# A change to a kernel

A Trainium2 kernel in raw Bass for eight cores. Each change is traced through the code before it is run; then its result is given, and at the end why.

## The inputs

From the reference program:

~~~python
D_MODEL = 2048
BATCH = 1
SEQ = 512
DEPTH = 2
DEC_BATCH = 8
DEC_SEQ = 4
PAST_LEN = 2048
PAGE_SIZE = 128
D_MIX = D_MODEL
HEAD_DIM = 64
D_ATT = D_MIX // 2
N_HEADS = D_ATT // HEAD_DIM
N_KV_HEADS = 4
GROUP = N_HEADS // N_KV_HEADS
D_KV = N_KV_HEADS * HEAD_DIM
WINDOW = 128
ROPE_THETA = 10000.0
D_POOL = D_MIX // 4
POOL_WINDOWS = (2, 4, 8, 16)
N_POOL_GROUPS = len(POOL_WINDOWS)
POOL_GROUP_DIM = D_POOL // N_POOL_GROUPS
POOL_HIST = max(POOL_WINDOWS) - 1
D_SGU = D_MIX - D_ATT - D_POOL
CHUNK = 128
N_SGU_HEADS = 4
SGU_HEAD_DIM = D_SGU // N_SGU_HEADS
SPLIT_SIZES = (D_ATT, D_KV, D_KV, D_ATT, D_POOL, D_POOL, D_SGU, D_SGU, D_SGU)
D_IN = sum(SPLIT_SIZES)
EPS = 1e-6
kernel_name = "hymba_swa_pool_sgu_step"
_drawn_inputs = setup_inputs
def setup_inputs(seed: int = 0) -> dict:
    key = jax.random.key(seed)
    ks = jax.random.split(key, 16)
    nrm = jax.random.normal
    win = min(WINDOW, PAST_LEN)
    return {
        "x_prompt": nrm(ks[0], (BATCH, SEQ, D_MODEL), jnp.float32),
        "x_sample": nrm(ks[1], (DEC_BATCH, DEC_SEQ, D_MODEL), jnp.float32),
        "cache_k": nrm(ks[2], (DEPTH, DEC_BATCH, win, N_KV_HEADS, HEAD_DIM), jnp.float32),
        "cache_v": nrm(ks[3], (DEPTH, DEC_BATCH, win, N_KV_HEADS, HEAD_DIM), jnp.float32),
        "state_pool": nrm(ks[4], (DEPTH, DEC_BATCH, POOL_HIST, D_POOL), jnp.float32),
        "w_in": nrm(ks[5], (DEPTH, D_MODEL, D_IN), jnp.float32) * D_MODEL ** -0.5,
        "w_out": nrm(ks[6], (DEPTH, D_MIX, D_MODEL), jnp.float32) * D_MIX ** -0.5,
        "norm_pre": 1.0 + 0.1 * nrm(ks[7], (DEPTH, D_MODEL), jnp.float32),
        "norm_post": 1.0 + 0.1 * nrm(ks[8], (DEPTH, D_MODEL), jnp.float32),
        "attn_sinks": 0.5 * nrm(ks[9], (DEPTH, N_HEADS), jnp.float32),
        "pool_w": nrm(ks[10], (DEPTH, N_POOL_GROUPS, POOL_GROUP_DIM, POOL_GROUP_DIM), jnp.float32) * POOL_GROUP_DIM ** -0.5,
        "pool_scale": 1.0 + 0.1 * nrm(ks[11], (DEPTH, D_POOL), jnp.float32),
        "sgu_ln_g": 1.0 + 0.1 * nrm(ks[12], (DEPTH, D_SGU), jnp.float32),
        "sgu_ln_b": 0.02 * nrm(ks[13], (DEPTH, D_SGU), jnp.float32),
        "sgu_w": nrm(ks[14], (DEPTH, N_SGU_HEADS, CHUNK, CHUNK), jnp.float32) * CHUNK ** -0.5,
        "sgu_b": 1.0 + 0.1 * nrm(ks[15], (DEPTH, N_SGU_HEADS, CHUNK), jnp.float32),
    }
def setup_inputs(seed=0):
    import zlib
    import numpy as np
    out = dict(_drawn_inputs(seed))
    spreads = {}
    factors = {'attn_sinks': 6.083, 'sgu_ln_b': 2.77}
    for name, (base, spread) in spreads.items():
        noise = np.random.default_rng([zlib.crc32(name.encode()), seed]).standard_normal(out[name].shape)
        drawn = base * np.exp(spread * noise) if base else spread * noise
        out[name] = __import__('jax').numpy.asarray(drawn.astype(out[name].dtype))
    for name, factor in factors.items():
        out[name] = (out[name] * factor).astype(out[name].dtype)
    return out
~~~

## The kernel

This version passes the check below. Parts that the changes do not touch are left out, as marked.

~~~python
from contextlib import ExitStack
import numpy as np
import concourse.bass as bass
from concourse import mybir
F32 = mybir.dt.float32
F32R = mybir.dt.float32r
ALU = mybir.AluOpType
ACT = mybir.ActivationFunctionType
AX_X = mybir.AxisListType.X
P = 128
CORES = 8
D = 2048
KT = D // P
DEPTH = 2
SEQ = 512
CB = SEQ // CORES
WIN = 128
HB = WIN // CB
DT = 4
# ... lines 20 to 30 left out
NCOL = SMP + DT
F = (WIN, 2 * WIN)
SLOTS = (HB + 1, 1)
JG = (0, HB)
NF = tuple(NCOL - f for f in F)
NFMAX = NF[0]
KEYS = WIN + CB
PADH = HIST + 1
EXT = tuple(PADH + s * CB + PADH + DT for s in SLOTS)
VS_LEAD, XB_LEAD = CB, PADH
NB = 56
KV0, VS0, Q0, XB0, U0, GB0, GC0, GA0, OUT0 = 0, 4, 8, 16, 20, 24, 28, 32, 40
COL = {VS0: 4096, Q0: 0, XB0: 2560, U0: 3584, GB0: 3072, GC0: 4608, GA0: 1536}
KV_COLS = (1280, 1408, 1024, 1152)
OUT_ORDER = list(range(8, 16)) + list(range(0, 8))
HK = KT // 2
RAW1, RAW2 = 5, 10
HS = (3, 5)
LEAD = (1, 2)
NZ = 4
A0, S0, PM0 = (16, 20), (16, 22), (24, 26)
# ... lines 52 to 65 stand in the diff
    return (n - Q0) // 4
def done_at(l, n):
    if not grouped(l, n):
        return n
    return n - n % 4 + 4 if GA0 <= n < OUT0 else n + 4
def unit_at(l, m, after):
    u, rest = divmod(m - after[l] - A0[l], UNIT_EVERY[l])
    return u if rest == 0 and 0 <= u < UNITS[l] else None
EVAC, GATE, GATED, MIXS = ([{} for _ in range(DEPTH)] for _ in range(4))
for _l in range(DEPTH):
    for _n in range(VS0, NB):
        if _n < OUT0 or not grouped(_l, _n):
            EVAC[_l].setdefault(done_at(_l, _n), []).append(_n)
        if GB0 <= _n < OUT0:
            _g = max(done_at(_l, _n) + 2 - _l, SILU_AT[_l] + (_n - GB0) // 2 if _n < GC0 else 0)
            GATE[_l].setdefault(max(done_at(_l, _n) + 1, SILU_AT[_l]), []).append(_n)
            GATED[_l].setdefault(min(_g, OUT0 + _l), []).append(_n)
            MIXS[_l].setdefault(min(_g + 1, OUT0 + _l), []).append(_n - GB0)
STEPS = [done_at(l, NB - 4) + 4 - 3 * l for l in range(DEPTH)]
SPLITS = [(l, n, hf) for l in range(DEPTH) for n in range(NB) for hf in range(2) if l == 0 or grouped(l, n)]
# ... lines 86 to 91 left out
HALVES = [(l, n, hf) for l in range(DEPTH) for n in range(VS0, NB) for hf in range(2)
          if (2 * (n % 4) + hf < 7 if grouped(l, n) else hf == 0)]
def side_plan(l):
    plan = {}
    def at(n, k, key):
        plan.setdefault((n, k), []).append(key)
    s = SLOTS[l]
    a0, s0 = A0[l], S0[l]
    at(*((VS0, 2), (KV0, 12))[l], ("xsum", 0))
    for i in range((s + HB + 1) // 2):
        at(VS0 + 1, 1, ("vt", i))
    for j in range(s):
        at(9 + j, 13, ("ln", j))
    at(12, 13, ("lns", 0))
    for u in range(UNITS[l]):
        at(a0 + u * UNIT_EVERY[l], -1, ("sc", u))
        at(a0 + u * UNIT_EVERY[l] + TURN_AT[l], 8 if u else 13, ("tp", u))
# ... lines 109 to 116 stand in the diff
        at(done_at(l, GC0 + h), 4, ("sg", h))
    if l < DEPTH - 1:
        at(NB - 1, KT, ("ysum", 0))
    else:
        for q in range(4):
            at(14 + 2 * q, 8, ("xt", q))
    return plan
def first_col(l, n):
    if n < VS0:
        return F[l] - WIN
    if VS0 <= n < Q0:
        return F[l] - VS_LEAD
    if XB0 <= n < U0:
# ... lines 130 to 133 left out
def duals(n):
    return sum(dual(0, i) for i in range(n + 1))
LANDS, BEFORE = {}, {}
_last, _uses = {}, {}
for _l in range(DEPTH):
    for _m in range(2 * NB):
        _slot = _m % (RAW1, RAW2)[_l]
        _at = (_l,) + divmod(_m, 2)
        LANDS[_at], BEFORE[_at] = (_slot, _uses.get(_slot, 0) + 1), _last.get(_slot)
        _last[_slot], _uses[_slot] = _at, _uses.get(_slot, 0) + 1
def side_bank(l, kind, i):
    return {"sc": i % 2, "vt": i, "tp": 2, "ss": (3 * i, i)[l], "spt": 2, "spv": 3, "pm": (i + 1 - l) % 2, "sg": i % 2}.get(kind, 3)
PLANS = [side_plan(l) for l in range(DEPTH)]
SIDE = {}
_turn = [0] * 4
for _l in range(DEPTH):
    for _n, _k in sorted(PLANS[_l]):
        for _key in PLANS[_l][(_n, _k)]:
            _b = side_bank(_l, *_key)
            SIDE[(_l,) + _key] = (_b, _turn[_b])
            _turn[_b] += 1
def program(nc, xt, w_units, cos_t, sin_t, mask_t, smask_t, inv_t, wmask_t, tri_t, ident_t, g_pre_t, g_post_t, g_row,
            kc, vc, kc_rows, vc_rows, state_t, sink_t, ssink_t, pool_w, pscale_t, ln_g, ln_b, wt_t, wts_t, bs_t,
            y_out, k_out, v_out, pool_out, vn_out, nk_s, nv_s):
    with ExitStack() as ctx:
# ... lines 159 to 164 left out
        mix = sb("mix", [P, KT, NFMAX])
        w = [sb(f"w{j}", [P, HK, P])[:, :, :] for j in range(RAW1)]
# ... lines 167 to 169 left out
        h = sb("h", [P, KT, NFMAX])
        with ExitStack() as groups:
            h2 = groups.enter_context(nc.sbuf_tensor("h2", [P, KT, 2, XB_LEAD + NF[1]], F32R))
        x_tok = h[0:NF[1], :, :].rearrange("p t n -> p (t n)")[:, 0:D]
        g_tok = sb("g_tok", [P, 2 * KT * (XB_LEAD + NF[1])])[0:NF[1], 0:D]
        for parts, n in ((w_hi, "w_hi"), (w_lo, "w_lo")):
            parts += [sb(f"{n}{j}", [P, HK, P], F32R) for j in range(HS[0], HS[1])]
        sb("layer1_rest", [P, 2 * KT * NCOL - KT * NFMAX - 2 * KT * (XB_LEAD + NF[1]) - 2 * (HS[1] - HS[0]) * HK * P])
        cos, sin, rms, acc = (sb(n, [P, NCOL]) for n in ("cos", "sin", "rms", "acc"))
        turn_t = sb("turn", [P, 2, NCOL])
        cosr, sinr = turn_t[:, 0, :], turn_t[:, 1, :]
        mask = sb("mask", [P, SLOTS[0], KEYS])
        smask = sb("smask", [NH, WIN + DT])
        inv = sb("inv", [P, 4, NFMAX])
        wmask = sb("wmask", [P, SLOTS[0], CB])
# ... lines 185 to 188 left out
        kct = sb("kct", [P, 2, WIN + DT])
# ... lines 190 to 193 left out
        wt, wts = sb("wt", [P, 4, SLOTS[0], CB]), sb("wts", [DT, 4, DT])
        bs = sb("bs", [P, 4, NFMAX])
        vz, krot = sb("vz", [P, 2, NCOL]), sb("krot", [P, 2, NCOL])
# ... lines 197 to 217 left out
        with ExitStack() as second:
            zt = second.enter_context(nc.sbuf_tensor("zt", [P, 4 * P], F32))
# ... lines 220 to 227 left out
        y_tok = [v_tok[0:NF[1], 2 * q:2 * q + 2, :].rearrange("p e n -> p (e n)") for q in range(3)] + [zt[0:NF[1], :]]
        y_junk = sq[0:NF[1], :, :].rearrange("p e n -> p (e n)")[:, 0:4 * P]
        y_sums, y_inv = sb("y_sums", [P, 4]), sb("y_inv", [P, 3])
        Z = [ctx.enter_context(nc.psum_tensor(f"z{j}", [P, 512], F32)) for j in range(NZ)]
        B = [ctx.enter_context(nc.psum_tensor(f"side{j}", [P, 512], F32)) for j in range(4)]
        x_in = [sem(f"x_in{q}") for q in range(len(XCHUNKS) - 1)]
        w_first, hi_first, lo_first = sem("w_first"), sem("hi_first"), sem("lo_first")
        w_landed = [sem(f"w_landed{j}") for j in range(RAW2)]
        tab_in, rot_in, ident_in, g_in, att_in, mix_in, out_done, y_done = (sem(n) for n in (
            "tab_in", "rot_in", "ident_in", "g_in", "att_in", "mix_in", "out_done", "y_done"))
        set_up, kv_used, half_used, z_ready, z_free, evac_done = (sem(n) for n in (
            "set_up", "kv_used", "half_used", "z_ready", "z_free", "evac_done"))
# ... lines 240 to 242 left out
        w_hi_ready, w_split, h_hi_ready, mix_hi_ready, mix_ready = (sem(n) for n in (
            "w_hi_ready", "w_split", "h_hi_ready", "mix_hi_ready", "mix_ready"))
        h_ready, sq_ready, acc_done, x_sum_done = sem("h_ready"), sem("sq_ready"), sem("acc_done"), sem("x_sum_done")
        yg_ready, upd_ready, x_ready, x_ready_v = sem("yg_ready"), sem("upd_ready"), sem("x_ready"), sem("x_ready_v")
        y_squared, y_total, y_rms, y_inv_ready, g_tok_in = (sem(n) for n in ("y_squared", "y_total", "y_rms", "y_inv_ready", "g_tok_in"))
        side_full = [sem(f"side_full{j}") for j in range(4)]
        side_free = [sem(f"side_free{j}") for j in range(4)]
        kv_raw, k_ready, kct_ready = sem("kv_raw"), sem("k_ready"), sem("kct_ready")
        max_ready, exp_ready, den_ready, norm_ready = (sem(n) for n in ("max_ready", "exp_ready", "den_ready", "norm_ready"))
        smax_ready, sexp_ready, sprob_ready = sem("smax_ready"), sem("sexp_ready"), sem("sprob_ready")
        wt_ready, pooled_ready = sem("wt_ready"), sem("pooled_ready")
        var_ready, std_ready, vn_ready = sem("var_ready"), sem("std_ready"), sem("vn_ready")
        silu_ready, gate_done = sem("silu_ready"), sem("gate_done")
# ... lines 256 to 267 left out
        class Sides:
# ... lines 269 to 272 left out
            def wait_free(self, *key):
                b, turn = SIDE[(self.l,) + key]
                if turn:
                    self.eng.wait_ge(side_free[b], turn)
            def wait_full(self, *key):
                b, turn = SIDE[(self.l,) + key]
                self.eng.wait_ge(side_full[b], turn + 1)
            def wait_read(self, *key):
                b, turn = SIDE[(self.l,) + key]
                self.eng.wait_ge(side_free[b], turn + 1)
            def filled(self, ins, *key):
                ins.then_inc(side_full[SIDE[(self.l,) + key][0]], 1)
            def freed(self, ins, *key):
                ins.then_inc(side_free[SIDE[(self.l,) + key][0]], 1)
        def gate_slot(l, n):
            return zr[:, n % GATES, 0:NF[l]]
        def gate_tile(n):
            return n - GA0 if n >= GA0 else n - GB0 + 8
        def evacuated(eng, l, n):
            if n in (2, 3):
                eng.wait_ge(k_ready, l * 2 + n - 1)
            else:
                eng.wait_ge(evac_done, l * (NB - 2) + (n + 1 if n < 2 else n - 1))
        def projected(eng, l, n):
            eng.wait_ge(z_ready, l * NB + (n - n % 4 + 4 if grouped(l, n) else n + 1))
# ... lines 298 to 304 left out
        def used(eng, l, n, hf):
            if n < VS0 and 2 * n + hf < 2 * VS0 - 1:
                eng.wait_ge(kv_used, l * (2 * VS0 - 1) + 2 * n + hf + 1)
            elif n < VS0:
                eng.wait_ge(z_ready, l * NB + VS0)
            elif (l, n, hf) in HALVES:
                eng.wait_ge(half_used, HALVES.index((l, n, hf)) + 1)
            elif grouped(l, n):
                eng.wait_ge(group_done, group(n) + 1)
            else:
                eng.wait_ge(z_ready, l * NB + n + 1)
        def low_ready(eng, at):
            eng.wait_ge(w_split, SPLITS.index(at) + 1)
        def mixed(l, i, part):
            if l:
                return mix2[:, i, part, :]
            if i < HK:
                return hs[:, 2 * i:2 * i + 2, part, 0:NFMAX // 2]
            return mix_late[:, i - HK, part, :]
        def mixer(l, i):
            t = mixes[l][:, OUT_ORDER[i], 0:NF[l]]
            return t.rearrange("p (a n) -> p a n", a=2) if l == 0 and i < HK else t
        def group_bank(n):
            return Z[group(n) % 2] if n < OUT0 else Z[group(n) - group(OUT0)]
# ... lines 329 to 331 left out
        def x_square(t):
            return sq_flat[:, t % 3 * NF[0]:(t % 3 + 1) * NF[0]]
        def y_at(n):
            return mix[:, n, 0:NF[0]]
        @block.sync
        def _(sp):
            def load_tables():
                for dst, src in ((mask[:, :, :], mask_t), (smask[:, :], smask_t), (wmask[:, :, :], wmask_t), (tri[:, :], tri_t),
                                 (inv[:, :, :].rearrange("p g n -> p (g n)"), inv_t.rearrange("g n -> (g n)").partition_broadcast(P)),
                                 (g_post[:, :], g_post_t)):
                    sp.dma_start(dst, src).then_inc(tab_in, 16)
            def load_turn():
                sp.dma_start(cos[:, :], cos_t).then_inc(rot_in, 16)
                sp.dma_start(sin[:, :], sin_t).then_inc(rot_in, 16)
                sp.dma_start(ident[:, :], ident_t).then_inc(ident_in, 16)
            def load_attention(l):
                for dst, src in ((kct[:, :, 0:WIN], kc[l]), (cv[:, :], vc[l]), (sink[:, :, :], sink_t[l]), (ssink[:, :], ssink_t[l])):
                    sp.dma_start(dst, src).then_inc(att_in, 16)
            def load_pooling(l):
                c0 = EXT[l] - DT - HIST
                for dst, src in ((ext[l][:, :, c0:c0 + HIST], state_t[l]),
# ... lines 353 to 364 stand in the diff
                slot, _ = LANDS[(l, n, hf)]
                before = BEFORE[(l, n, hf)]
                if before in SPLITS:
                    low_ready(sp, before)
                elif before:
                    used(sp, *before)
                elif slot >= RAW2 - 2:
                    sp.wait_ge(x_ready, KT)
                src = w_units[l, n, :, hf * HK * P:(hf + 1) * HK * P].rearrange("p (t c) -> p t c", c=P)
                if (l, n, hf) == (0, 0, 0):
# ... lines 375 to 400 stand in the diff
                        load_attention(0)
                    if l == 0 and n == VS0 + 2:
                        load_pooling(0)
                        load_spatial(0)
# ... lines 405 to 423 stand in the diff
                            sp.dma_start(g_tok[r0:r1, :], g_row.partition_broadcast(r1 - r0)).then_inc(g_tok_in, 16)
                    for hf in range(2):
                        m = 2 * n + hf
                        c = m + (m > 0)
# ... lines 428 to 439 stand in the diff
            for l in range(DEPTH):
                side = Sides(pe, l)
                s, f, nf, ub = SLOTS[l], F[l], NF[l], UBASE[l]
                kv0 = f - WIN
                def turn(out, src):
                    return pe.transpose(out, src, ident[0:src.shape[0], 0:src.shape[0]])
                def keep_warm(count):
                    for _ in range(count):
                        pe.matmul(B[2][:, 0:CB], ones[:, :], ones[:, 0:CB], start=True, stop=True)
                def xsum(_):
                    if l == 0:
                        pe.wait_ge(acc_done, KT - 1)
# ... lines 452 to 454 left out
                def x_turn(q):
                    pe.wait_ge(x_ready, (DEPTH - 1) * KT)
                    for j in range(4):
                        mm = turn(side.bank("xt", q)[0:nf, j * P:(j + 1) * P], x[:, 4 * q + j, f:NCOL])
                    return mm
                def ysum(_):
                    pe.wait_ge(acc_done, (l + 1) * ADDS)
                    pe.matmul(side.bank("ysum", 0)[:, 0:nf], ones[:, :], acc[:, 0:nf], start=True, stop=False)
# ... lines 463 to 465 left out
                    return pe.matmul(side.bank("ysum", 0)[:, 0:nf], ones[:, :], sq[:, (KT - 1) % 2, 0:nf], start=False, stop=True)
                def v_turn(i):
# ... lines 468 to 471 left out
                    for e in (2 * i, 2 * i + 1):
# ... lines 473 to 479 left out
                        for t in range(2):
                            mm = turn(o[0:size, (e % 2) * 256 + t * P:(e % 2) * 256 + (t + 1) * P], vz[:, t, c0:c0 + size])
                    return mm
                def scores(u):
                    g, j = divmod(u, s)
# ... lines 485 to 487 left out
                    for hp in range(2):
                        mm = pe.matmul(side.bank("sc", u)[:, hp * KEYS:(hp + 1) * KEYS],
                                       q_rot[p0:p0 + HD, g // 2, j, 2 * hp:2 * hp + 2, :].rearrange("p e q -> p (e q)"),
                                       krot[p0:p0 + HD, g // 2, kv0 + j * CB:kv0 + j * CB + KEYS], start=True, stop=True)
                    return mm
                def turn_probs(u):
                    pe.wait_ge(norm_ready, ub + u + 1)
                    o = side.bank("tp", u)
                    for hp in range(2):
                        turn(o[:, hp * P:(hp + 1) * P], prob[:, u % 2, hp, 0:P])
                        mm = turn(o[0:CB, 256 + hp * P:256 + (hp + 1) * P], prob[:, u % 2, hp, P:KEYS])
                    return mm
                def values(u):
                    g, j = divmod(u, s)
# ... lines 502 to 507 left out
                def sample_scores(i):
                    evacuated(pe, l, XB0 - 1)
                    pe.wait_ge(att_in, 16 * NATT * (l + 1))
                    pe.wait_ge(kct_ready, l + 1)
                    for t in range(2):
                        mm = pe.matmul(side.bank("ss", i)[0:NH, t * (WIN + DT):(t + 1) * (WIN + DT)],
                                       q_smp[i * HD:(i + 1) * HD, t, :, :].rearrange("p e t -> p (e t)"), kct[i * HD:(i + 1) * HD, t, :], start=True, stop=True)
                    return mm
                def sample_turn(_):
                    pe.wait_ge(sprob_ready, l + 1)
                    o = side.bank("spt", 0)
# ... lines 519 to 522 left out
                def sample_values(_):
                    side.wait_read("spt", 0)
# ... lines 525 to 531 left out
                def pool_mix(g):
                    pe.wait_ge(pooled_ready, l * 4 + g + 1)
                    pe.wait_ge(mix_in, 16 * NMIX * (l + 1))
# ... lines 535 to 544 left out
                def spatial(hh):
                    pe.wait_ge(vn_ready, sum(SLOTS[:l + 1]) + l + 1)
# ... lines 547 to 553 left out
                def side_jobs(n, k):
                    for key in PLANS[l].get((n, k), ()):
                        side.wait_free(*key)
# ... lines 557 to 584 left out
                def group_turn(q):
# ... lines 586 to 589 left out
                    for j in range(4):
                        turn(turned(n + j), zt[0:c, j * P:(j + 1) * P]).then_inc(z_ready, 1)
# ... lines 592 to 667 left out
        def _(act):
# ... lines 669 to 671 left out
            def split(l, n, hf):
                if (l, n, hf) not in SPLITS:
                    return
                slot, use = LANDS[(l, n, hf)]
                c = 0
                if (l, n, hf) == (0, 0, 0):
                    act.wait_ge(w_first, 16)
                    c = VS0
                    act.activation(w_hi[0][:, 0:c, :], w[slot][:, 0:c, :], ACT.Copy).then_inc(hi_first, 1)
                act.wait_ge(w_landed[slot], 16 * use)
                if SHARER[(l, n, hf)]:
                    used(act, *SHARER[(l, n, hf)])
                act.activation(w_hi[WHERE[(l, n, hf)]][:, c:HK, :], w[slot][:, c:HK, :], ACT.Copy).then_inc(w_hi_ready, 1)
# ... lines 685 to 691 left out
            def split_mixer(l, i):
                act.wait_ge(gate_done, l * KT + i + 1)
                act.activation(mixed(l, i, 0), mixer(l, i), ACT.Copy).then_inc(mix_hi_ready, 1)
            for l in range(DEPTH):
                side = Sides(act, l)
                s, f, nf, ub = SLOTS[l], F[l], NF[l], UBASE[l]
                kv0 = f - WIN
                def root(key, dst, src):
                    side.wait_full(key, 0)
# ... lines 701 to 706 left out
                def exps(u):
                    act.wait_ge(max_ready, ub + u + 1)
# ... lines 709 to 717 left out
                def swap_query(n):
                    act.wait_ge(z_free, duals(n))
                    for q in range(4):
                        a, b = q * 32, (q ^ 1) * 32
                        act.activation(zz[a:a + 32, 1, 0:nf], zz[b:b + 32, 0, 0:nf], ACT.Copy).then_inc(q_swapped, 1)
                def swap_key(t):
# ... lines 724 to 726 left out
                    for q in range(4):
                        a, b = q * 32, (q ^ 1) * 32
                        act.activation(ksw[a:a + 32, t, kv0:NCOL], krot[b:b + 32, t, kv0:NCOL], ACT.Copy).then_inc(k_swapped, 1)
                def attended(u):
                    g, j = divmod(u, s)
# ... lines 732 to 753 left out
                def sample_probs_out():
                    side.wait_full("spt", 0)
                    o = side.bank("spt", 0)
                    act.activation(pst[:, 0, :], o[:, 0:NKV * NH], ACT.Copy)
                    side.freed(act.activation(pst[0:DT, 1, :], o[0:DT, NKV * NH:2 * NKV * NH], ACT.Copy), "spt", 0)
                def sample_attended():
                    side.wait_full("spv", 0)
                    for e in range(2):
                        o = side.bank("spv", 0)[0:HD, 0:NKV * NH].rearrange("p (i e t) -> p i e t", e=2, t=DT)[:, :, e, :]
                        ins = act.activation(mixes[l][e * HD:(e + 1) * HD, 0:8, nf - DT:nf], o, ACT.Copy)
                    side.freed(ins, "spv", 0)
# ... lines 765 to 767 left out
                for t in range(KT):
                    gain = g_pre[:, l * KT + t:l * KT + t + 1]
                    if l == 0:
                        if t == 0:
                            act.wait_ge(g_in, 16)
                        if t in XCHUNKS:
                            act.wait_ge(x_in[XCHUNKS.index(t)], 16)
                        act.activation(hs[:, t, 0, :], x[:, t, :], ACT.Copy, scale=gain).then_inc(h_hi_ready, 1)
                        if t in SPLIT_AFTER:
                            split(0, *divmod(SPLIT_AFTER.index(t), 2))
                        if t >= 3:
                            act.wait_ge(acc_done, t - 2)
                        act.activation((acc if t == 0 else sq[:, t % 2, :])[:, kv0:NCOL], x[:, t, kv0:NCOL], ACT.Square).then_inc(sq_ready, 1)
                    else:
                        act.wait_ge(x_ready, (l - 1) * KT + t + 1)
                        act.activation(h[:, t, :], x[:, t, kv0:NCOL], ACT.Copy, scale=gain).then_inc(h_ready, 1)
                        if t >= 4:
                            act.wait_ge(x_sum_done, t - 3)
                        act.activation(acc[:, kv0:NCOL] if t == 0 else x_square(t), x[:, t, kv0:NCOL], ACT.Square).then_inc(sq_ready, 1)
                if l == 0:
                    for m in range(len(SPLIT_AFTER), 2 * VS0 - 1):
                        split(l, *divmod(m, 2))
                if l == 0:
                    for m in range(2 * VS0 - 1, 2 * VS0 + 2):
                        split(l, *divmod(m, 2))
                else:
                    root("xsum", rms[:, kv0:NCOL], side.bank("xsum", 0)[:, kv0:NCOL])
# ... lines 795 to 801 stand in the diff
                    act.activation(dst, Z[n][:, 0:NCOL - kv0], ACT.Copy).then_inc(kv_raw, 1)
                    if l == 0 and n == 1:
                        split(l, VS0 + 1, 0)
                if l == 0:
                    root("xsum", rms[:, kv0:NCOL], side.bank("xsum", 0)[:, kv0:NCOL])
                for m in range(VS0, STEPS[l]):
                    if l and m % 4 == 0 and Q0 < m <= OUT0:
                        q = group(m) - 1
                        act.wait_ge(group_done, q + 1)
                        if q:
                            act.wait_ge(z_ready, l * NB + Q0 + 4 * q)
                        c = NCOL - first_col(l, Q0 + 4 * q)
                        act.activation(zt[0:c, :], Z[q % 2][0:c, :], ACT.Copy).then_inc(zt_ready, 1)
                    if l and m % 4 == 0 and m > OUT0:
                        q = m // 4 - 1 - OUT0 // 4
                        act.wait_ge(group_done, group(m))
                        if q:
                            act.wait_ge(y_squared, q)
                        act.activation(y_junk, group_bank(m - 4)[0:nf, :], ACT.Square, accum_out=y_sums[0:nf, q:q + 1]).then_inc(y_squared, 1)
                    if l == 0 and m > VS0:
                        split(l, m + LEAD[l], 0)
                    if l == 0 and Q0 < m <= XB0:
# ... lines 824 to 838 left out
                    if l:
                        split(l, m + LEAD[l], 0)
                    if l or m != OUT0:
                        split(l, m + LEAD[l], 1)
# ... lines 843 to 851 left out
                    if m == VS0 + 3:
                        evacuated(act, l, 3)
                        act.activation(kct[:, :, WIN:WIN + DT], krot[:, :, SMP:NCOL], ACT.Copy).then_inc(kct_ready, 1)
                    g = m - PM0[l]
                    if 0 <= g < 4:
                        act.wait_ge(mix_in, 16 * NMIX * (l + 1))
                        side.wait_full("pm", g)
                        side.freed(act.activation(mixes[l][:, 8 + g, 0:nf], side.bank("pm", g)[:, 0:nf], ACT.Copy, scale=pscale[:, g:g + 1]), "pm", g)
                    q = (m - 15) / 2
                    if l == DEPTH - 1 and q in range(4):
                        q = int(q)
                        side.wait_full("xt", q)
                        side.freed(act.activation(x_tok[:, q * 4 * P:(q + 1) * 4 * P], side.bank("xt", q)[0:nf, :], ACT.Copy), "xt", q)
# ... lines 865 to 888 left out
                    for n in [n for n in EVAC[l].get(m, ()) if n >= OUT0]:
# ... lines 890 to 893 left out
                        act.activation(acc[:, 0:nf] if i == 0 else sq[:, i % 2, 0:nf], y_at(i), ACT.Square).then_inc(sq_ready, 1)
                if l < DEPTH - 1:
                    root("ysum", rms[:, 0:nf], side.bank("ysum", 0)[:, 0:nf])
                else:
                    act.wait_ge(y_total, 1)
                    act.activation(y_inv[0:nf, 1:2], y_inv[0:nf, 0:1], ACT.Sqrt, bias=eps[0:nf, 0:1], scale=1.0 / D).then_inc(y_rms, 1)
                    act.wait_ge(y_inv_ready, 1)
                    act.wait_ge(yg_ready, 3)
                    act.activation(y_tok[2], y_tok[2], ACT.Copy, scale=y_inv[0:nf, 2:3]).then_inc(y_scaled, 1)
        @block.vector
        def _(dve):
            own = Own(dve, own_v)
            def split(l, n, hf):
                at = (l, n, hf)
                if at in SPLITS:
                    c = 0
                    if at == (0, 0, 0):
                        c = VS0
                        dve.wait_ge(hi_first, 1)
                        dve.tensor_tensor(w_lo[0][:, 0:c, :], w[LANDS[at][0]][:, 0:c, :], w_hi[0][:, 0:c, :].bitcast(F32), ALU.subtract).then_inc(lo_first, 1)
                    dve.wait_ge(w_hi_ready, SPLITS.index(at) + 1)
                    dve.tensor_tensor(w_lo[WHERE[at]][:, c:HK, :], w[LANDS[at][0]][:, c:HK, :], w_hi[WHERE[at]][:, c:HK, :].bitcast(F32), ALU.subtract
                                      ).then_inc(w_split, 1)
# ... lines 917 to 919 left out
            def normalise_y(t):
                dve.scalar_tensor_tensor(y_at(t), y_at(t), g_post[:, t:t + 1], rpost[:, 0:NF[0]], ALU.mult, ALU.mult).then_inc(upd_ready, 1)
            for l in range(DEPTH):
                side = Sides(dve, l)
                s, f, nf, ub = SLOTS[l], F[l], NF[l], UBASE[l]
                kv0 = f - WIN
                ln_rows = [(j, P) for j in range(s)] + [(3, DT)]
                def evacuate(n):
# ... lines 928 to 934 left out
                    if l or n:
                        dve.wait_ge(evac_done, l * (NB - 2) + (n if n < 2 else n - 2))
                    if dual(l, n):
                        dve.wait_ge(lo_ready, duals(n))
                        apart(dve)
                        dst = zz[:, 0, 0:nc_]
                        dve.tensor_tensor(dst, zl[:, n % 2, 0:nc_], z, ALU.add).then_inc(z_free, 1)
# ... lines 942 to 982 left out
                def turn_key(t):
# ... lines 984 to 988 left out
                    dve.tensor_tensor(krot[:, t, c], krot[:, t, c], ksw[:, t, c], ALU.subtract).then_inc(k_ready, 1)
                def windows(g):
                    if g == 0:
                        dve.wait_ge(set_up, 2 + DEPTH)
                    dve.wait_ge(mix_in, 16 * NMIX * (l + 1))
# ... lines 994 to 997 left out
                    src, shift = a, 1
                    for i in range(g + 1):
                        dst = (win_a, win_b)[i % 2]
                        own.mark(dve.tensor_tensor(dst[:, 2 * shift - 1:e], src[:, 2 * shift - 1:e], src[:, shift - 1:e - shift], ALU.add))
                        own.settle()
                        src, shift = dst, 2 * shift
# ... lines 1004 to 1009 left out
                def mask_weights(hh):
                    dve.wait_ge(mix_in, 16 * NMIX * (l + 1))
                    j = slice(JG[l], JG[l] + s)
                    dve.tensor_tensor(wt[:, hh, j, :], wt[:, hh, j, :], wmask[:, j, :], ALU.mult).then_inc(wt_ready, 1)
                    if hh == 3:
                        dve.tensor_tensor(wts[:, :, :], wts[:, :, :], tri[:, :].unsqueeze(1).broadcast_to((DT, 4, DT)), ALU.mult).then_inc(wt_ready, 1)
                def add_square(phase, i, c0, c1):
# ... lines 1017 to 1019 left out
                    dve.tensor_tensor(acc[:, c0:c1], acc[:, c0:c1], sq[:, i % 2, c0:c1], ALU.add).then_inc(acc_done, 1)
                def maxima(u):
# ... lines 1022 to 1025 left out
                    for hp in range(2):
                        ins = dve.tensor_tensor_reduce(prob[:, u % 2, hp, :], side.bank("sc", u)[:, hp * KEYS:(hp + 1) * KEYS], mask[:, JG[l] + j, :],
                                                       1.0, NEG, ALU.add, ALU.max, c[:, 0, hp:hp + 1])
                    side.freed(ins, "sc", u)
                    side.wait_read("sc", u)
                    own.mark(dve.scalar_tensor_tensor(c[:, 2, :], c[:, 0, :], -SCALE, sink[:, g, :], ALU.mult, ALU.min))
                    own.settle()
                    dve.tensor_tensor(c[:, 3, :], c[:, 2, :], sink[:, g, :], ALU.subtract).then_inc(max_ready, 1)
                def denominators(u):
                    c = sm[:, u % 2, :, :]
                    dve.wait_ge(exp_ready, ub + u + 1)
                    own.mark(dve.tensor_tensor(c[:, 1, :], c[:, 4, :], es[:, u % 2, :], ALU.add))
                    own.settle()
                    dve.reciprocal(c[:, 5, :], c[:, 1, :]).then_inc(den_ready, 1)
                def sample_read():
                    for i in range(2):
                        side.wait_full("ss", i)
                        side.freed(dve.tensor_tensor(ps[:, i:NKV:2, :],
                                                     side.bank("ss", i)[0:NH, 0:2 * (WIN + DT)].rearrange("p (e k) -> p e k", e=2),
                                                     smask[:, :].unsqueeze(1).broadcast_to((NH, 2, WIN + DT)), ALU.add), "ss", i)
                def sample_maxima():
# ... lines 1047 to 1049 left out
                    own.mark(dve.tensor_reduce(sms[:, 0, :], ps[:, :, :], AX_X, ALU.max))
                    own.settle()
                    own.mark(dve.scalar_tensor_tensor(sms[:, 2, :], sms[:, 0, :], -SCALE, ssink[:, :], ALU.mult, ALU.min))
                    own.settle()
                    dve.tensor_tensor(sms[:, 3, :], sms[:, 2, :], ssink[:, :], ALU.subtract).then_inc(smax_ready, 1)
                def sample_probs():
                    dve.wait_ge(sexp_ready, l + 1)
                    own.mark(dve.tensor_tensor(sms[:, 1, :], sms[:, 4, :], ess[:, :], ALU.add))
# ... lines 1058 to 1060 left out
                    dve.tensor_tensor(ps[:, :, :], ps[:, :, :], sms[:, 5, :].unsqueeze(2).broadcast_to((NH, NKV, WIN + DT)),
                                      ALU.mult).then_inc(sprob_ready, 1)
                def gate(n):
                    o, a = mixes[l][:, gate_tile(n), 0:nf], gate_slot(l, n)
                    dve.wait_ge(silu_ready, l * KT + n - GB0 + 1)
                    if n < GC0:
                        side.wait_read("pm", n - GB0)
                    elif n == GA0:
                        side.wait_read("pv", UNITS[l] - 1)
                        side.wait_read("spv", 0)
                    apart(dve)
                    if GC0 <= n < GA0:
                        hh = n - GC0
                        side.wait_read("sg", hh)
                        apart(dve)
                        own.mark(dve.tensor_tensor(o, o, sgt[:, hh % 2, 0:nf], ALU.mult))
                        own.settle()
                    dve.tensor_tensor(o, o, a, ALU.mult).then_inc(gate_done, 1)
                if l == 0:
                    for t in range(KT):
# ... lines 1081 to 1083 left out
                        dve.scalar_tensor_tensor(hs[:, t, 1, :], x[:, t, :], g_pre[:, t:t + 1], hs[:, t, 0, :].bitcast(F32), ALU.mult,
                                                 ALU.subtract).then_inc(h_ready, 1)
                        if t in SPLIT_AFTER:
                            split(0, *divmod(SPLIT_AFTER.index(t), 2))
# ... lines 1088 to 1090 left out
                    for m in range(len(SPLIT_AFTER), 2 * VS0 + 3):
                        split(l, *divmod(m, 2))
                    dve.wait_ge(rot_in, 32)
                else:
                    for step in range(KT + 3):
                        if step < KT:
                            normalise_y(step)
                        t = step - 1
                        if 0 <= t < KT:
                            dve.wait_ge(upd_ready, t + 1)
                            xs = x[:, t, F[0]:NCOL]
                            dve.tensor_tensor(xs, xs, y_at(t), ALU.add).then_inc(x_ready, 1)
                        t = step - 3
                        if t >= 1:
                            dve.wait_ge(sq_ready, 2 * KT + t + 1)
                            if t > 1:
# ... lines 1107 to 1113 stand in the diff
                if l:
                    evacuated(dve, l - 1, 3)
                own.mark(dve.tensor_tensor(cosr[:, kv0:NCOL], cos[:, kv0:NCOL], rms[:, kv0:NCOL], ALU.mult))
                own.mark(dve.tensor_tensor(sinr[:, kv0:NCOL], sin[:, kv0:NCOL], rms[:, kv0:NCOL], ALU.mult))
                own.settle()
                if l:
                    for t in range(0, KT, 4):
                        dve.wait_ge(h2_hi_ready, t // 4 + 1)
                        dve.tensor_tensor(h2[:, t:t + 4, 1, :], h[:, t:t + 4, WIN - XB_LEAD:], h2[:, t:t + 4, 0, :].bitcast(F32),
                                          ALU.subtract).then_inc(h2_ready, 1)
                if l == 0:
                    split(l, VS0 + 1, 1)
                for n in range(2):
                    evacuate(n)
                dve.wait_ge(att_in, 16 * NATT * (l + 1))
                if l == 0:
                    dve.wait_ge(tab_in, 16 * NTAB)
                own.mark(dve.tensor_scalar(sink[:, :, :], sink[:, :, :], -1.0, None, ALU.mult))
                own.mark(dve.tensor_scalar(ssink[:, :], ssink[:, :], -1.0, None, ALU.mult))
                for m in range(VS0, STEPS[l]):
# ... lines 1134 to 1136 left out
                    if l == 0 and m > VS0:
                        split(l, m + LEAD[l], 0)
                    if l == 0 and Q0 < m <= XB0:
# ... lines 1140 to 1149 left out
                    if l:
                        split(l, m + LEAD[l], 0)
# ... lines 1152 to 1174 left out
                    if r in range(len(ln_rows)):
                        j, p = ln_rows[int(r)]
                        dve.wait_ge(mix_in, 16 * NMIX * (l + 1))
# ... lines 1178 to 1180 left out
                        own.mark(dve.scalar_tensor_tensor(v, v, mv[0:p, j, 0:1], lnp[0:p, 0, :], ALU.subtract, ALU.mult))
                        own.settle()
                        dve.scalar_tensor_tensor(v, v, rstd[0:p, j:j + 1], lnp[0:p, 1, :], ALU.mult, ALU.add).then_inc(vn_ready, 1)
                    if l or m > VS0 and m != OUT0:
                        split(l, m + LEAD[l], 1)
# ... lines 1186 to 1196 left out
                    if l == 0 and m == OUT0:
                        split(l, m + LEAD[l], 1)
                    for n in EVAC[l].get(m, ()):
                        if GC0 <= n < GA0:
                            hh = n - GC0
                            side.wait_full("sg", hh)
                            side.freed(dve.tensor_tensor(sgt[:, hh % 2, 0:nf], side.bank("sg", hh)[:, 0:nf], bs[:, hh, NFMAX - nf:NFMAX], ALU.add),
                                       "sg", hh)
                        if n < OUT0:
                            evacuate(n)
                            continue
                        dve.wait_ge(z_ready, n + 1)
                        dve.wait_ge(lo_ready, duals(n))
                        dve.tensor_tensor(y_at(n - OUT0), zl[:, n % 2, 0:nf], Z[n % NZ][:, 0:nf], ALU.add).then_inc(evac_done, 1)
                        if 1 <= n - OUT0 < KT - 1:
# ... lines 1212 to 1222 stand in the diff
                    side.wait_read("ysum", 0)
                    own.mark(dve.reciprocal(rpost[:, 0:nf], rms[:, 0:nf]))
                    own.settle()
            nf = NF[-1]
            dve.wait_ge(y_rms, 1)
            dve.reciprocal(y_inv[0:nf, 2:3], y_inv[0:nf, 1:2]).then_inc(y_inv_ready, 1)
            dve.wait_ge(y_inv_ready, 1)
            dve.wait_ge(yg_ready, 4)
            apart(dve)
            for q in (3, 0, 1):
                xs = x_tok[:, q * 4 * P:(q + 1) * 4 * P]
                dve.scalar_tensor_tensor(xs, y_tok[q], y_inv[0:nf, 2:3], xs, ALU.mult, ALU.add).then_inc(x_ready_v, 1)
            xs = x_tok[:, 2 * 4 * P:3 * 4 * P]
            dve.wait_ge(y_scaled, 1)
            dve.tensor_tensor(xs, xs, y_tok[2], ALU.add).then_inc(x_ready_v, 1)
        @block.gpsimd
        def _(pool):
            pool.memset(ones[:, :], 1.0 / D).then_inc(set_up, 1)
            pool.memset(eps[:, :], EPS).then_inc(set_up, 1)
            for l in range(DEPTH):
                pool.memset(ext[l][:, :, PADH + SLOTS[l] * CB:PADH + SLOTS[l] * CB + 1], 0.0).then_inc(set_up, 1)
def tables(c):
# ... lines 1245 to 1251 left out
    j = np.arange(SLOTS[0])[None, :, None]
    diff = q + WIN - k
    mask = np.where((diff >= 0) & (diff < WIN) & (CB * (c - NPRE + j) + k >= 0), 0.0, NEG)
    t, kk = (np.arange(NH) % DT)[:, None], np.arange(WIN + DT)[None, :]
    smask = np.where((kk > t) & (kk - WIN <= t), 0.0, NEG)
    full = np.maximum(pos[F[0]:], 0)
    inv = np.stack([1.0 / np.minimum(w, full + 1.0) for w in POOLW])
    src, dst = r[:, None, None], np.arange(CB)[None, None, :]
    odd = ((c - HB + np.arange(SLOTS[0])) % 2 == 1)[None, :, None]
    wmask = np.where(src < CB, odd, src - CB <= dst)
# ... lines 1262 to 1265 left out
def lay_out(c, a):
# ... lines 1267 to 1271 left out
    half = (c - HB + np.arange(SLOTS[0])) % 2
    w = a["sgu_w"].transpose(0, 3, 1, 2)
    wt = np.stack([np.concatenate([w[:, 0:CB, :, hf * CB:(hf + 1) * CB], w[:, hf * CB:(hf + 1) * CB, :, hf * CB:(hf + 1) * CB]], 1)
                   for hf in half], 3)
    bs = np.concatenate([a["sgu_b"][:, :, hf * CB:(hf + 1) * CB] for hf in half] + [a["sgu_b"][:, :, 0:DT]], 2)
    sinks = a["attn_sinks"].reshape(DEPTH, NKV, 2, 2)
    return {
        "xt": xc.T.reshape(KT, P, NCOL).transpose(1, 0, 2),
        "kc": a["cache_k"][:, c].reshape(DEPTH, WIN, 2, P).transpose(0, 3, 2, 1),
        "vc": a["cache_v"][:, c].reshape(DEPTH, WIN, NKV * HD),
        "kc_rows": a["cache_k"][:, c].reshape(DEPTH, WIN, NKV * HD),
        "vc_rows": a["cache_v"][:, c].reshape(DEPTH, WIN, NKV * HD),
# ... lines 1284 to 1286 left out
        "wt": wt, "wts": w[:, 0:DT, :, 0:DT], "bs": bs,
# ... lines 1288 to 1338 left out
~~~

## The check

Each version is built for the chip and then run in the instruction-level simulator with its race detector on. The run must end, and the outputs must be finite and agree with the reference within bounds. A version can fail by a data race, a semaphore race, a deadlock, NaN or inf, wrong values, a read of memory that it has not written, or a refusal by the build. The simulator fills memory that was never written with NaN and refuses most reads of bytes that still belong to an earlier tile. The race detector takes semaphore waits and drains, with what follows from them, as order. Queue order serves between TensorE's matmuls and transposes, except in the row-tile case below; on another engine it does not order a compute instruction's write after an earlier compute instruction's read, whatever the distance. It also counts as data races, when nothing orders them, two engines on one PSUM bank and 32-partition quadrant, reads included; two matmuls from different row tiles of one tiling mode into one bank and quadrant; and two Pool instructions in which different Q7 cores both read or both write the same 16 partitions, the cores being counted from each operand's start partition. A wait on an engine's compute instruction covers its earlier compute instructions. Most reads of SBUF or PSUM bytes last written under another tensor's name are refused, padding included.

## Change 1, to the kernel above

~~~diff
--- before.py
+++ after.py
@@ -52,14 +52,15 @@
 WIN_AT, MASK_AT, BN_AT, STD_AT, LN_AT = ((19, 1), (21, 2)), 7, (16, 12), (20, 15), ((23, 1), (25, 2))
 UNIT_EVERY, EXP_AT, DEN_AT, TURN_AT, VALUE_AT, OUT_AT = (1, 2), (0, 1), (0, 2), (1, 3), (2, 5), (2, 6)
 GATES = 4
+GAIN_AT = (OUT0 + 6, OUT0 + 10, OUT0 + 14, NB)
 SILU_AT = (OUT0 - 12, 0)
 UNITS = tuple(NKV * s for s in SLOTS)
 UBASE = (0, UNITS[0])
-XCHUNKS = (0, 1, 2, 4, 8, 12, KT)
-SPLIT_AFTER = (0, 3, 7, 11, 13, 15)
+XCHUNKS = (0, 1, 2, 4, 6, 8, 10, 12, 14, KT)
+SPLIT_AFTER = (0, 1, 3, 5, 7, 9, 11, 13)
 WARM = (12, 5, 16)
 ADDS = 2 * KT - 3
-NTAB, NATT, NMIX, OUTS = 6, 4, 8, 6
+NTAB, NATT, NMIX, OUTS = 6, 4, 8, (8, 4)
 def grouped(l, n):
     return l == DEPTH - 1 and n >= Q0
 def group(n):
@@ -109,8 +110,8 @@
         at(a0 + u * UNIT_EVERY[l] + VALUE_AT[l], 4, ("pv", u))
     at(s0, 15, ("ss", 0))
     at(s0, 15, ("ss", 1))
-    at(s0 + 5, 13, ("spt", 0))
-    at(s0 + 6, 13, ("spv", 0))
+    at(s0 + 6, 2, ("spt", 0))
+    at(s0 + 7, 2, ("spv", 0))
     for g in range(4):
         at(PM0[l] + g, 2, ("pm", g))
     for h in range(4):
@@ -353,12 +354,14 @@
                                  (poolw[:, :, :], pool_w[l].rearrange("g c d -> c g d")), (pscale[:, :], pscale_t[l])):
                     sp.dma_start(dst, src).then_inc(mix_in, 16)
             def load_spatial(l):
-                for dst, src in ((wt[:, :, :, :], wt_t[l]), (wts[:, :, :], wts_t[l])):
+                j = slice(JG[l], JG[l] + SLOTS[l])
+                for dst, src in ((wt[:, :, j, :], wt_t[l][:, :, j, :]), (wts[:, :, :], wts_t[l])):
                     sp.dma_start(dst, src).then_inc(mix_in, 16)
             def load_norm(l, i):
                 sp.dma_start(lnp[:, i, :], (ln_g, ln_b)[i][l].partition_broadcast(P)).then_inc(mix_in, 16)
             def load_bias(l):
-                sp.dma_start(bs[:, :, :].rearrange("p h n -> p (h n)"), bs_t[l].rearrange("h n -> (h n)").partition_broadcast(P)).then_inc(mix_in, 16)
+                c = slice(NFMAX - NF[l], NFMAX)
+                sp.dma_start(bs[:, :, c], bs_t[l][:, c].partition_broadcast(P)).then_inc(mix_in, 16)
             def load_x(t0, t1, q):
                 sp.dma_start(x[:, t0:t1, :], xt[:, t0:t1, :]).then_inc(x_in[q], 16)
             def load_half(l, n, hf):
@@ -375,26 +378,28 @@
                     sp.dma_start(w[slot][:, 0:VS0, :], src[:, 0:VS0, :]).then_inc(w_first, 16)
                     load_x(XCHUNKS[1], XCHUNKS[2], 1)
                     sp.dma_start(w[slot][:, VS0:HK, :], src[:, VS0:HK, :]).then_inc(w_landed[slot], 16)
+                    sp.wait_ge(w_first, 16)
                     return
                 sp.dma_start(w[slot], src).then_inc(w_landed[slot], 16)
             def write_keys(l):
                 evacuated(sp, l, 1)
                 evacuated(sp, l, 3)
-                for dst, src in ((v_out[l], vz[:, :, NCOL - DT - WIN:NCOL]), (k_out[l], krot[:, :, NCOL - DT - WIN:NCOL]),
-                                 (nk_s[l], kc_rows[l, DT:WIN]), (nv_s[l], vc_rows[l, DT:WIN])):
+                for dst, src in ((v_out[l], vz[:, :, NCOL - DT - WIN:NCOL]), (k_out[l], krot[:, :, NCOL - DT - WIN:NCOL])):
                     sp.dma_start(dst, src).then_inc(out_done, 16)
+            def write_cache(l):
+                for dst, src in ((nk_s[l], kc_rows[l, DT:WIN]), (nv_s[l], vc_rows[l, DT:WIN])):
+                    sp.dma_start(dst, src).then_inc(out_done, 16)
+            def values_read(key):
+                b, turn = SIDE[(0,) + key]
+                sp.wait_ge(side_free[b], turn + 1)
             def write_rows(l):
                 evacuated(sp, l, U0 - 1)
                 sp.wait_ge(vn_ready, sum(SLOTS[:l + 1]) + l + 1)
                 sp.dma_start(pool_out[l], ext[l][:, :, EXT[l] - DT - PADH - HIST:EXT[l]]).then_inc(out_done, 16)
                 sp.dma_start(vn_out[l], vn[0:DT, 3, :]).then_inc(out_done, 16)
             for l in range(DEPTH):
-                late = ((RAW1, RAW2)[l] + 1) // 2
+                late = (RAW1 + 1) // 2
                 for n in range(NB):
-                    if n == VS0 + 6 + late:
-                        write_keys(l)
-                    if n == GB0 + 4 + late:
-                        write_rows(l)
                     if l == 0 and n == VS0:
                         load_turn()
                         load_tables()
@@ -405,19 +410,27 @@
                         load_norm(0, 0)
                         load_norm(0, 1)
                         load_bias(0)
-                    if l == 0 and n == OUT0 + 3:
-                        sp.wait_ge(gate_done, GC0 - GB0)
+                    if l == 0 and n == VS0 + 6 + late:
+                        write_keys(0)
+                    if l == 0 and XB0 + 1 <= n <= XB0 + DEPTH:
+                        write_cache(n - XB0 - 1)
+                    if l == 0 and n == GB0 + 4 + late:
+                        write_rows(0)
+                    if l == 0 and n == GA0 - 1:
+                        values_read(("spv", 0))
+                        sp.wait_ge(max_ready, UNITS[0])
+                        load_attention(1)
+                    if l == 0 and n == GA0:
+                        values_read(("pm", 3))
                         load_pooling(1)
-                    if l == 0 and n == OUT0 + 4:
-                        sp.wait_ge(gate_done, GA0 - GB0)
+                    if l == 0 and GA0 + 1 <= n <= GA0 + 2:
+                        sp.wait_ge(vn_ready, SLOTS[0] + 1)
+                        load_norm(1, n - GA0 - 1)
+                    if l == 0 and n == GA0 + 4:
+                        values_read(("sg", 3))
                         load_spatial(1)
-                    if l == 0 and OUT0 + 5 <= n < OUT0 + 7:
-                        load_norm(1, n - OUT0 - 5)
-                    if l == 0 and n == OUT0 + 7:
+                    if l == 0 and n == GA0 + 5:
                         load_bias(1)
-                    if l == 0 and n == OUT0 + 8:
-                        sp.wait_ge(gate_done, GA0 - GB0 + 1)
-                        load_attention(1)
                     if l == DEPTH - 1 and n == OUT0 + 8:
                         sp.wait_ge(group_done, group(OUT0))
                         for r0, r1 in ((0, CB), (CB, NF[1])):
@@ -428,12 +441,14 @@
                         if l == 0 and c + 1 < len(XCHUNKS):
                             load_x(XCHUNKS[c], XCHUNKS[c + 1], c)
                         load_half(l, n, hf)
+            write_keys(DEPTH - 1)
+            write_rows(DEPTH - 1)
             for i, q in enumerate((3, 0, 1, 2)):
                 sp.wait_ge(x_ready_v, i + 1)
                 for r0, r1 in ((0, CB), (CB, NF[1])):
                     sp.dma_start(y_out[r0:r1, q * 4 * P:(q + 1) * 4 * P], x_tok[r0:r1, q * 4 * P:(q + 1) * 4 * P]).then_inc(y_done, 16)
             sp.wait_ge(y_done, 16 * 8)
-            sp.wait_ge(out_done, 16 * OUTS * DEPTH)
+            sp.wait_ge(out_done, 16 * sum(OUTS))
         @block.tensor
         def _(pe):
             pe.wait_ge(set_up, 2)
@@ -795,7 +810,7 @@
                     act.wait_ge(h_ready, (l + 1) * KT)
                     for t in range(0, KT, 4):
                         act.activation(h2[:, t:t + 4, 0, :], h[:, t:t + 4, WIN - XB_LEAD:], ACT.Copy).then_inc(h2_hi_ready, 1)
-                    act.wait_ge(out_done, 16 * OUTS * l)
+                    act.wait_ge(out_done, 16 * OUTS[0] * l)
                 for n in range(VS0):
                     act.wait_ge(z_ready, l * NB + n + 1)
                     dst = vz[:, n, kv0:NCOL] if n < 2 else krot[:, n - 2, kv0:NCOL]
@@ -1107,7 +1122,7 @@
                                 dve.wait_ge(x_sum_done, t - 1)
                                 apart(dve)
                             dve.tensor_tensor(acc[:, kv0:NCOL], acc[:, kv0:NCOL], x_square(t), ALU.add).then_inc(x_sum_done, 1)
-                    dve.wait_ge(out_done, 16 * OUTS * l)
+                    dve.wait_ge(out_done, 16 * OUTS[0] * l)
                 side.wait_read("xsum", 0)
                 own.mark(dve.reciprocal(rms[:, kv0:NCOL], rms[:, kv0:NCOL]))
                 own.settle()
@@ -1212,11 +1227,14 @@
                             add_square(1, n - OUT0, 0, nf)
                     if l and m % 4 == 0 and m > OUT0:
                         q = m // 4 - 1 - OUT0 // 4
+                        if q == 3:
+                            dve.wait_ge(y_squared, q + 1)
+                            dve.tensor_reduce(y_inv[0:nf, 0:1], y_sums[0:nf, :], AX_X, ALU.add).then_inc(y_total, 1)
+                    if l and m in GAIN_AT:
+                        q = GAIN_AT.index(m)
                         dve.wait_ge(y_squared, q + 1)
                         dve.wait_ge(g_tok_in, 32)
-                        if q == 3:
-                            dve.tensor_reduce(y_inv[0:nf, 0:1], y_sums[0:nf, :], AX_X, ALU.add).then_inc(y_total, 1)
-                        dve.tensor_tensor(y_tok[q], group_bank(m - 4)[0:nf, :], g_tok[:, q * 4 * P:(q + 1) * 4 * P], ALU.mult).then_inc(yg_ready, 1)
+                        dve.tensor_tensor(y_tok[q], group_bank(OUT0 + 4 * q)[0:nf, :], g_tok[:, q * 4 * P:(q + 1) * 4 * P], ALU.mult).then_inc(yg_ready, 1)
                     if m == S0[l]:
                         sample_read()
                 if l < DEPTH - 1:
~~~

### Trace

1. The diff in order.
 - Constants: new `GAIN_AT`. `XCHUNKS` goes from 6 chunks to 9, which also sizes `x_in`. `SPLIT_AFTER` goes from 6 entries to 8. `OUTS` becomes `(8, 4)`.
 - Side plan: `spt` moves from (s0+5, 13) to (s0+6, 2) and `spv` from (s0+6, 13) to (s0+7, 2), on PSUM side banks 2 and 3.
 - `load_spatial` and `load_bias` load only the slots or columns of layer `l` (`wt`, `bs`).
 - `load_half` gains `sp.wait_ge(w_first, 16)`.
 - `write_keys` is split, giving `write_cache`, and `values_read` is new. Layer 1's tables are loaded at n = 31 to 37, and layer 1's key, value and row writes move behind the loop.
 - The final `out_done` wait and the layer waits use the new `OUTS`.
 - The gain products on Vector move to `GAIN_AT`.

2. `XCHUNKS` on SP. Here `c = m + (m > 0)`, with a load while `c + 1 < 10`. At m=0 chunk 0 is loaded, and chunk 1 goes inside `load_half(0,0,0)`. m=1 loads chunk 2, m=4 chunk 5, m=7 chunk 8 (t 14 to 15). All nine chunks go out once. Raw slots are m%5, so m=5 waits for the split of m=0 and m=6 for that of m=1. Chunk 8 goes out behind m=6's wait, which needs only x tiles 0 and 1. No cycle forms there.

3. `SPLIT_AFTER` on Scalar, in the t loop: `split(0, *divmod(SPLIT_AFTER.index(t), 2))`. t=0 splits m=0, t=1 m=1, t=3 m=2, t=7 m=4, t=13 m=7. Could a sharer wait block Scalar? `SHARER` is left out. `w_first` covers `w[slot][:, 0:VS0, :]`, four tiles for the first x tile, so a half appears to hold two x tiles by four column tiles. With three hi buffers (HS[0] = 3), m=3 at t=5 would need m=0 used, meaning x tiles 0 and 1. m=7 at t=13 would need m=4, tiles 8 and 9. Those are already produced, so no stall follows from the printed lines.

4. What follows that loop on Scalar? `for m in range(len(SPLIT_AFTER), 2 * VS0 - 1)` was `range(6, 7)` and gave m=6. It is now `range(8, 7)`, empty. Next, for l=0, comes `for m in range(2 * VS0 - 1, 2 * VS0 + 2)`, which is `range(7, 10)`: m=7, 8, 9. The diff does not alter this loop. So m=7, that is (0, 3, 1), is split at t=13 and again here. The only early return in `split` is `if (l, n, hf) not in SPLITS`, and (0,3,1) is in `SPLITS` at index 7. Nothing removes the duplicate.

5. Vector for comparison: t=13 splits m=7 once, then `range(len(SPLIT_AFTER), 2 * VS0 + 3)` is `range(8, 11)`: m=8, 9, 10. Vector therefore splits m=7 only once, and the two engines no longer match.

6. The semaphore count. Scalar's `w_hi_ready` values are: m=0 gives 1, through m=7 gives 8 at t=13, the second m=7 gives 9, m=8 gives 10 and m=9 gives 11. Vector's split of m=8 executes `dve.wait_ge(w_hi_ready, SPLITS.index(at) + 1)`, i.e. 9. The duplicate meets it, before the Scalar activation that writes `w_hi[WHERE[m=8]]`. Vector then reads that buffer in `ALU.subtract` with nothing ordering it after Scalar's write. For m=9 the wait is 10, met by m=8's copy, and the lag of one persists for every later unit. `w_lo` is formed from an old hi part, or the read overlaps the write.

7. Does another wait restore that order? Vector's other wait in `split` is `hi_first`, for m=0 only. The raw tile's arrival is seen through Scalar's wait on `w_landed`, which the early increment for m=8 does not cover either. So even the read of `w[3]` for m=8 may run before its DMA lands. Vector then issues `w_split`, which lets SP overwrite slot m%5 while Scalar is still to read it.

8. The second copy itself. It writes `w_hi[WHERE[m=7]]` and reads `w[2]`. After Vector's first split of m=7, `w_split` is 8 and `low_ready(sp, before)` lets SP load m=12 into slot 2 (12%5). Scalar's second read of `w[2]` waits on `w_landed[2]` only at the old use count, and no line orders that load behind the read. TensorE reads this hi buffer for m=7's matmuls as well, and the rewrite waits only for the buffer's earlier sharer, never for m=7's own use. Both are unordered overlaps.

9. Could this be a semaphore race instead? All `w_hi_ready` increments come from Scalar in its own strict FIFO order, so which increment meets 9 is fixed: the duplicate. The fault is in the memory accesses. Nothing hangs either: the count only runs high, and waits are `wait_ge`.

10. Remaining places, side plan. For l=0, `spt` (22,2) still lies between `tp` at (21,8) and (22,8), and `spv` (23,2) between `pv` at (22,4) and (23,4). For l=1, (28,2) lies between (27,8) and (29,8), and (29,2) between `pv` at (27,4) and (29,4). Turn order is kept. The Scalar call sites are left out.

11. Early table loads. `load_attention(1)` at n=31 waits for `spv` freed, which closes `kct`, `cv` and `ssink`, and for `max_ready` 12 = 4·3, whose increment sits on the last `sink` read. `load_pooling(1)` waits for `pm` 3 freed, the Scalar read of `pscale`; that chain also passed `mix_in` 128. `lnp` is guarded by `vn_ready` 4. `wt` and `bs` follow `sg` 3 freed, on the instruction reading `bs`. These waits need PE up to step 31, and weights through unit 35 are issued by n=36, so no cycle shows. Slices `wt[:, :, 2:3, :]` and `bs[:, :, NFMAX-nf:]` match their readers.

12. Outputs: layer 0 sends two key and value writes, two row writes and four cache writes, 8 in all. Layer 1 sends 4. The waits 16·8 and 16·12 agree. `GAIN_AT`: q=0 at m=46 reads `group_bank(40)`, and q=3 reads at m=56. `y_squared` guards each read against Scalar on the same bank.

13. Forecast: the duplicated Scalar split of m=7 is certain in the issued program. Vector's m=8 read of `w_hi` and `w` runs unordered against Scalar's write and the DMA, and the m=7 rewrite runs unordered against TensorE's reads. Wrong values could follow, but the race detector should report a data race first.

Verdict before the run: it fails with a data race (chance of passing: 3 in 100).

### Result

The version failed with a data race.

~~~text
RaceCondition: Single-core race (core 0)
READ(w2) without proper synchronization with prior op WRITE(w2) that updates w_landed2 to 48, but this READ only waited on w_landed2 >= 32. The prior op is SDMA packets on HWDGE queue of SP (qSPDynamicHW) engines 0,1,2,3,4,5,6,7,8,9,10,11,12,13,14,15 (#43 on engine 0).
Prior Instruction I-104 :  SP DMACopy wait:S[w_split]>=8 out=[dt.float32@w2_set:[[1024, 128], [1, 1024]]] in=[dt.float32@in_w_units_set+1572864:[[2048, 128], [1, 1024]]] queue=qSPDynamicHW mode=Copy oob_is_err=True cce_op=AluOpType.bypass single_packet=False ant_dge_precooked=True  update:S[w_landed2]+=16
Current Instruction I-4229 : ACT Activation wait:S[kv_used]>=5 out=[dt.float32r@w_hi1_set:[[1024, 128], [1, 1024]]] in=[dt.float32@w2_set:[[1024, 128], [1, 1024]], 0, 1, 0] func=ActivationFunctionType.Copy  update:S[w_hi_ready]++1
~~~

## Trying a fix

Steps 4 and 8 found it. I-4229 is Scalar's second copy of m=7 (`kv_used` >= 5, reading `w2` into `w_hi1`). I-104, behind `w_split` >= 8, loads m=12 into that slot, taking `w_landed2` from the awaited 32 to 48. Scalar's later split range must start after `SPLIT_AFTER`.

~~~diff
--- before.py
+++ after.py
@@ -804,5 +804,5 @@
                         split(l, *divmod(m, 2))
                 if l == 0:
-                    for m in range(2 * VS0 - 1, 2 * VS0 + 2):
+                    for m in range(max(len(SPLIT_AFTER), 2 * VS0 - 1), 2 * VS0 + 2):
                         split(l, *divmod(m, 2))
                 else:
~~~

The range becomes 8 and 9, so Scalar copies each half once, `w_hi_ready` again equals the split index plus one, and Vector's `w_split` 8 follows the only copy of m=7. Both engines then split in the same order. The patch adds no count or space. The remaining risk is a fault that stopping here hid: the early table loads of layer 1, the moved side jobs or the late output writes, some of whose readers are left out. Chance of passing: 80 in 100.

The patched version passed the check.

The pass confirms that copying m=7 once removes the reported pair in the simulator, and the check finds no second fault; the patched version was not run on a chip. The patch cures the fault and adds no wait, so it gives up neither an overlap nor a part of the change. The first remainder loop on Scalar stays, empty. The early table loads and late writes passed together, none tested alone.

## Why change 1 failed

The deciding rule is in the Trainium skill's overview page: engines run independently, and only semaphores order them. A counting wait is met by a number, not by a named unit, so each engine has to split every half once. The kernel before the change had the same fixed start, but its six entries made the two loops on Scalar meet at 7.

A chip could give wrong values: the reread can take bytes of m=12 into the hi part of m=7, and `w_hi_ready` runs one ahead, so Vector may subtract before Scalar has written.

The trace in hindsight. Step 4 decided it, by working out `range(8, 7)` beside the untouched `range(7, 10)`. Step 8 named the very pair reported.

Step 13 put Vector's m=8 read first; the message shows the raw-slot pair instead. That early read follows from the printed counts, but no run reports it. The patched version lacks it, since Scalar there issues one `w_hi_ready` per split half.

Step 3's "two x tiles by four column tiles" was inferred with `SHARER` left out. Step 10 left Scalar's call sites open; the patched version's pass settles that for the simulator.

To carry over. When a list that peels units off a loop changes length, run every loop that takes up the remainder on each engine: one whose start is a fixed number can repeat units and put a counting semaphore ahead by as many.
